# A change to a kernel

A Trainium2 kernel in raw Bass. Each change is traced through the code before it is run; then its result is given, and at the end why.

## The inputs

From the reference program:

~~~python
D_MODEL = 1024
BATCH = 1
SEQ = 256
DEPTH = 2
N_MIXERS = 2
N_CONV_LAYERS = (DEPTH + 1) // 2
N_MLA_LAYERS = DEPTH // 2
N_DENSE_LAYERS = (DEPTH + 1) // 2
N_MOE_LAYERS = DEPTH // 2
CONV_WIDTH = 3
N_HEADS = 8
QK_NOPE_DIM = 128
QK_ROPE_DIM = 64
QK_HEAD_DIM = QK_NOPE_DIM + QK_ROPE_DIM
V_HEAD_DIM = 128
Q_LORA_RANK = 384
KV_LORA_RANK = 256
ROPE_THETA = 10000.0
Q_BLOCK = 128
D_FF_DENSE = 2816
N_EXPERTS = 8
TOP_K = 2
D_FF_EXPERT = 2048
EPS = 1e-6
DEPTH_2 = 1
CHUNK = 64
MEM_LEN = 256
FOX_HEADS = 8
FOX_HEAD_DIM = 64
FOX_WIDTH = FOX_HEADS * FOX_HEAD_DIM
POOL_WIDTH = D_MODEL - FOX_WIDTH
POOL_WINDOWS = (2, 4, 8, 16)
POOL_GROUPS = len(POOL_WINDOWS)
POOL_GROUP_DIM = POOL_WIDTH // POOL_GROUPS
IN_COLS = 3 * FOX_WIDTH + POOL_WIDTH + FOX_HEADS
MEM_HEADS = 4
MEM_HEAD_DIM = 128
MEM_WIDTH = MEM_HEADS * MEM_HEAD_DIM
D_FF = ((-(-8 * D_MODEL // 3) + 255) // 256) * 256
_drawn_inputs = setup_inputs
def setup_inputs(seed=0):
    out = dict(first_inputs(seed))
    for name, value in second_inputs(seed + 1).items():
        if name != "x":
            out[name + "_2"] = value
    return out
def setup_inputs(seed=0):
    import zlib
    import numpy as np
    out = dict(_drawn_inputs(seed))
    spreads = {}
    factors = {'mla_q_a_norm': 8.0,
     'mla_kv_a_norm': 6.504,
     'mla_q_norm': 8.0,
     'mla_k_norm': 7.701,
     'g_q_fox_2': 6.218,
     'g_k_fox_2': 8.0,
     'g_mem_q_2': 8.0,
     'g_mem_kv_2': 8.0,
     'g_q_mem_2': 8.0,
     'g_k_mem_2': 8.0,
     'g_ffn_2': 8.0}
    for name, (base, spread) in spreads.items():
        noise = np.random.default_rng([zlib.crc32(name.encode()), seed]).standard_normal(out[name].shape)
        drawn = base * np.exp(spread * noise) if base else spread * noise
        out[name] = __import__('jax').numpy.asarray(drawn.astype(out[name].dtype))
    for name, factor in factors.items():
        out[name] = (out[name] * factor).astype(out[name].dtype)
    return out
~~~

## The kernel

This version passes the check below. Parts that the changes do not touch are left out, as marked.

~~~python
from contextlib import ExitStack
import concourse.bass as bass
import numpy as np
from concourse import mybir
P = 128
F32 = mybir.dt.float32
F32R = mybir.dt.float32r
I32 = mybir.dt.int32
ALU = mybir.AluOpType
ACT = mybir.ActivationFunctionType
AX = mybir.AxisListType
D = 1024
KD = D // P
T = 2
S = T * P
HALF = 512
# ... lines 17 to 25 left out
HEADS, NOPE, ROPE = 8, 128, 64
QK = NOPE + ROPE
# ... lines 28 to 36 left out
FOX_HEADS, FOX_DIM = 8, 64
FOX = FOX_HEADS * FOX_DIM
WINDOWS = (2, 4, 8, 16)
MEM_HEADS, MEM_DIM = 4, 128
MEM = MEM_HEADS * MEM_DIM
NEG = -1e30
TURNED_JOBS, PUT_JOBS, OVER_JOBS = 6, 5, 7
TURN_BANKS = (2, 3, 6, 7)
GATHER_JOBS = 2
FIRST_PUT = GATHER_JOBS + TURNED_JOBS * (E - 1)
# ... lines 47 to 52 stand in the diff
C_IDENT, C_MASK, C_BEFORE, C_UPTO, C_ONES, C_IOTA, C_FREQ, C_TIE, C_ASIDE, C_SEL = np.cumsum(
    [0, P, P, P, P, P, P, ROPE // 2, E, 2 * T]).tolist()
C_END = C_SEL + FOX_HEADS * P
def shape_constants():
# ... lines 57 to 95 left out
        for c0, n in FF_GROUPS:
# ... lines 97 to 99 left out
    for half in range(2):
# ... lines 101 to 131 left out
        half, q = by_half(j)
# ... lines 133 to 136 left out
def build(nc, A, out, upto=None):
# ... lines 138 to 141 left out
    for chunks in (first, last):
# ... lines 143 to 147 left out
    with ExitStack() as ctx:
        sems = {}
        def sem(name):
            if name not in sems:
                sems[name] = ctx.enter_context(nc.semaphore(name))
            return sems[name]
# ... lines 154 to 161 left out
        xT_hi = sb("xT_hi", [P, KD, S], F32R)
        xT_lo = sb("xT_lo", [P, KD, S], F32R)
# ... lines 164 to 185 left out
        ident = const[:, C_IDENT:C_IDENT + P]
        causal = sb("causal", [P, 2, P], mybir.dt.bfloat16)
        earlier = const[:, C_BEFORE:C_BEFORE + P]
# ... lines 189 to 191 left out
        M = {}
# ... lines 193 to 223 left out
        region(mem=[P, T, D])
# ... lines 225 to 237 left out
        bank = [ctx.enter_context(nc.psum_tensor(f"bank{i}", [P, HALF], F32)) for i in range(8)]
# ... lines 239 to 246 left out
        W1, W2 = Stream("w1", first), Stream("w2", last)
# ... lines 248 to 271 left out
        def split_high(i, e, stream):
# ... lines 273 to 281 left out
            nc.scalar.activation(w_hi[:, slot, :n], raw_of(i, stream)[:, :n], ACT.Copy).then_inc(stream.high, 1)
# ... lines 283 to 298 left out
        def before(part, signal):
            times, by = gives[signal]
            names = list(by)
            return times * sum(by[n] for n in names[:names.index(part)])
# ... lines 303 to 316 left out
        def g(name, k=0):
            return gain[:, GAIN_AT[name] + k:GAIN_AT[name] + k + 1]
# ... lines 319 to 330 left out
        def _(sp):
            sp.dma_start(ident, A["shape_const"][:, :P]).then_inc(sem("loaded_ident"), 16)
# ... lines 333 to 376 left out
            for half in range(2):
                sp.wait_ge(sem("x_updated"), before(parts[-1], "x_updated") + 2 * half + 2)
# ... lines 379 to 383 left out
        def _(pool):
            def small(dst, src, name, scattered=False):
                pool.dma_start(dst, src, allow_slow_non_contiguous=scattered).then_inc(sem("loaded_" + name), 16)
# ... lines 387 to 391 left out
            def load_rows(name, src, n):
                pool.dma_start(rows[at[name]:at[name] + n, :], src).then_inc(sem("loaded_gains"), 16)
            def rows_of(v):
                return v.rearrange("(k p) -> k p", p=P)
            def load_pair(name, src):
                for half in (0, 1):
                    pool.dma_start(rows[at[name]:at[name] + 1, half * FOX_DIM:(half + 1) * FOX_DIM],
                                  src).then_inc(sem("loaded_gains"), 16)
# ... lines 400 to 419 left out
            if "moe" in parts:
# ... lines 421 to 423 left out
                pool.wait_ge(sem("x_updated"), before("mla", "x_updated") + 4)
# ... lines 425 to 440 left out
            if "fox" in parts:
                pool.wait_ge(sem("x_updated"), before("moe", "x_updated") + 4)
# ... lines 443 to 448 left out
                pool.wait_ge(W2.high, 2)
                small(M["mem"][:, :, :], A["mem_2"][0].rearrange("(t p) d -> p t d", p=P), "mem")
                pool.wait_ge(W2.high, 4)
# ... lines 452 to 454 left out
        def _(act):
# ... lines 456 to 459 left out
            def used(w, i):
                w.ahead(i)
                act.wait_ge(w.stream.used, i + 1)
# ... lines 463 to 467 left out
            def norm(p, src, ready, gname, hi, ss, rt, between=None):
                table(ACT.Sqrt)
                for b in range(4):
# ... lines 471 to 477 stand in the diff
                act.wait_ge(sem(ready[1][0]), ready[1][1])
                mean_square(p, src, ss, rt)
            def mean_square(p, src, ss, rt):
                for t in range(T):
                    ins = A_(junk[:, t, :], src[:, t, :], ACT.Square, accum_out=ss[:, t:t + 1])
                    ins.then_inc(sem("squares"), 1)
                act.wait_ge(sem("squares"), before(p, "squares") + T)
                A_(rt[:, :], ss[:, :], ACT.Sqrt, bias=eps[:, :], scale=1.0 / D).then_inc(sem("root"), 1)
            def ffn(p, w):
                first_chunk, hi = start_of[p + "_up"], M[p + "_hi"]
                norm(p, x, x_ready[p], GAIN_OF[p], xT_hi, sumsq, root)
                act.wait_ge(sem("rinv"), before(p, "rinv") + 1)
                turned = 0
                def act_high(group):
                    nonlocal turned
                    for j in range(FF_GROUPS[group][1] // S):
                        act.wait_ge(sem("act_turned"), before(p, "act_turned") + turned + 1)
                        b = 4 + 2 * (group % 2) + j
                        A_(hi[:, 2 * turned:2 * turned + 2, :].rearrange("p k s -> p (k s)"), bank[b][:, :],
                           ACT.Copy).then_inc(sem("act_high"), 1)
# ... lines 498 to 513 left out
            def attention(p, n_heads, blocks, scale, turn, value_part, filler=None, turned=0):
                st, p_, pT = M[p + "_st"], M[p + "_p"], M[p + "_pT"]
                width = blocks[-1][1]
                def exps(h):
                    act.wait_ge(sem("scores_ready"), before(p, "scores_ready") + h + 1)
                    if h >= 2:
                        act.wait_ge(sem("pT_turned"), before(p, "pT_turned") + h - 1)
                    for t, (a, b) in enumerate(blocks):
                        ins = A_(p_[:, h % 2, a:b], bank[SCORE_BANKS[p][h % 2]][:, a:b], ACT.Exp,
                                 bias=st[:, h % 2, 1, t:t + 1], scale=scale(t, h), accum_out=st[:, h % 2, 2, t:t + 1])
                    ins.then_inc(sem("exps_done"), 1)
                def copy_turned(h):
                    act.wait_ge(sem("pT_turned"), before(p, "pT_turned") + h + 1)
                    if h >= 2:
                        act.wait_ge(sem("values_in_psum"), before(p, "values_in_psum") + h - 1)
                    A_(pT[:, h % 2, :], bank[7][:, :width], ACT.Copy).then_inc(sem("pT"), 1)
                def value_high(h):
                    act.wait_ge(sem("values_in_psum"), before(p, "values_in_psum") + h + 1)
                    dst, src = value_part(h, xT_hi)
                    A_(dst, src, ACT.Copy).then_inc(sem("value_high"), 1)
                def filled(h):
                    if filler:
                        filler(h)
                for i in range(-2, n_heads + 1):
                    for stage, h in ((turn, i + 2), (copy_turned, i), (value_high, i - 1), (filled, i), (exps, i + 1)):
                        if 0 <= h < n_heads and not (stage is turn and h < turned):
                            stage(h)
            act.wait_ge(sem("zeroed"), 2)
            act.wait_ge(sem("gains_turned"), 1)
            A_(gain[:, :KD], bank[0][:, :KD], ACT.Copy).then_inc(sem("gains_ready"), 1)
# ... lines 544 to 547 left out
            A_(gain[:, KD:], bank[7][:, KD:N_GAINS], ACT.Copy).then_inc(sem("gains_ready"), 1)
# ... lines 549 to 553 left out
            A_(nsin[:, :, :], sin[:, :, :], ACT.Copy, scale=-1.0).then_inc(sem("rope_tables"), 1)
            act.wait_ge(sem("gains_ready"), 2)
            act.wait_ge(sem("rinv"), before("conv", "rinv") + 1)
# ... lines 557 to 561 left out
            def conv_v_turned(half):
                for j in range(2):
                    act.wait_ge(sem("conv_v_turned"), 2 * half + j + 1)
                    k = 4 * half + 2 * j
                    A_(M["vT"][:, k:k + 2, 2:], bank[4 + j][:, :].rearrange("p (k s) -> p k s", k=2),
                       ACT.Copy).then_inc(sem("conv_vT"), 1)
# ... lines 568 to 585 left out
            if "mla" in parts:
                dn, q, kv, tmp = M["dn"], M["q"], M["kv"], M["tmp"]
                norm("mla", x, x_ready["mla"], GAIN_OF["mla"], xT_hi, sumsq, root)
                act.wait_ge(sem("rinv"), before("mla", "rinv") + 1)
# ... lines 590 to 596 left out
                for j in range(2):
                    used(w1, i + 2 * j + 1)
                    for t in range(T):
                        ins = A_(dn[:, t, j * n:(j + 1) * n], bank[2 * j + t][:, :n], ACT.Copy,
                                 scale=rinv[:, t:t + 1])
# ... lines 602 to 627 left out
                act.wait_ge(sem("mla_k_squares"), HEADS // 2)
                act.wait_ge(sem("mla_k_bias"), 1)
                for t in range(T):
                    ins = A_(M["qk_root"][:, t, HEADS:], M["qk_ss"][:, t, HEADS:], ACT.Sqrt, bias=M["k_bias"][:, t:t + 1],
                             scale=1.0 / QK)
                ins.then_inc(sem("mla_qk_root"), 1)
                w1.ahead(start_of["mla_uq"])
                def turn(h):
                    act.wait_ge(sem("mla_nope_turned"), h + 1)
                    if h >= 2:
                        act.wait_ge(sem("scores_in_psum"), before("mla", "scores_in_psum") + h - 1)
                    A_(M["qkT"][:, h % 2, :S], bank[4][:, :S], ACT.Copy, scale=g("q_nope"))
                    A_(M["qkT"][:, h % 2, S:], bank[4][:, S:], ACT.Copy, scale=g("k_nope")).then_inc(sem("mla_qkT"), 1)
                in_junk = D // QK
                for pair in range(UQ_GROUPS):
                    act.wait_ge(W1.used, start_of["mla_uq"] + pair + 1)
                    for t in range(T):
                        ins = A_(q[:, t, pair * 2 * QK:(pair + 1) * 2 * QK], bank[2 * (pair % 2) + t][:, :2 * QK], ACT.Copy,
                                 scale=M["c_rinv"][:, t:t + 1])
# ... lines 647 to 650 left out
                    for h in (2 * pair, 2 * pair + 1):
                        for t in range(T):
                            at_ = HALF + ((h - in_junk) * T + t) * QK
# ... lines 654 to 665 left out
            if "moe" in parts:
                h_, rt, rc = M["h"], M["rt"], M["rc"]
                act.wait_ge(sem("loaded_router"), 16)
                A_(router_hi[:, :, :], router[:, :, :], ACT.Copy).then_inc(sem("router_high"), 1)
# ... lines 670 to 675 left out
                def job_high(number, b, dst):
                    act.wait_ge(sem("moe_job"), number + 1)
                    A_(dst.rearrange("p k s -> p (k s)"), bank[b][:, :], ACT.Copy).then_inc(sem("moe_job_high"), 1)
# ... lines 679 to 682 left out
                def silu(e, number, quarter):
                    act.wait_ge(W1.used, MOE0 + KD + EXPERT_CHUNKS * e)
                    act.wait_ge(sem("moe_job"), number)
                    A_(M["e_act"][:, quarter, :], bank[quarter][:, :], ACT.Silu).then_inc(sem("moe_silu_done"), 1)
                def expert(e):
# ... lines 688 to 703 left out
                    act.wait_ge(W1.used, MOE0 + EXPERT_CHUNKS + EXPERT_CHUNKS * e)
# ... lines 705 to 708 left out
                def expert_put(e, n, number, job, last):
                    for c in range(EXPERT_CHUNKS):
# ... lines 711 to 717 left out
                        if c == 22:
                            act.wait_ge(W1.used, MOE0 + c + EXPERT_CHUNKS * e)
# ... lines 720 to 723 left out
                            A_(M["y"][:, :HALF], bank[0][:, :], ACT.Copy).then_inc(sem("moe_y"), 1)
                    act.wait_ge(W1.used, MOE0 + EXPERT_CHUNKS + EXPERT_CHUNKS * e)
                    A_(M["y"][:, HALF:], bank[1][:, :], ACT.Copy).then_inc(sem("moe_y"), 1)
                A_(M["y"][:, :], const[:, :D], ACT.Copy, scale=0.0).then_inc(sem("moe_y"), 1)
# ... lines 728 to 742 left out
            if "fox" in parts:
                act.wait_ge(W1.used, MOE0 + E * EXPERT_CHUNKS + over * (E * EXPERT_CHUNKS))
# ... lines 745 to 748 left out
                A_(forget_hi[:, :, :], forget_w[:, :, :], ACT.Copy).then_inc(sem("forget_high"), 1)
                act.wait_ge(sem("rinv"), before("fox", "rinv") + 1)
                for j in range(2):
                    used(w2, 2 * j + 1)
                    for t in range(T):
                        ins = A_(z[:, t, j * HALF:(j + 1) * HALF], bank[2 * j + t][:, :], ACT.Copy,
                                 scale=rinv[:, t:t + 1])
# ... lines 756 to 763 left out
                A_(M["f_root"][:, :, :], M["f_ss"][:, :, :], ACT.Sqrt, bias=eps[:, :], scale=1.0 / FOX_DIM)\
# ... lines 765 to 769 left out
                w2.ahead(start_of["mem_kv"] - 3)
                for k in range(FOX_HEADS // 2):
                    act.wait_ge(sem("fox_pair_turned"), k + 1)
                    if k == 0:
# ... lines 774 to 782 stand in the diff
                    rows_ = slice(FOX_DIM * (h % 2), FOX_DIM * (h % 2 + 1))
                    return o[rows_, h // 2, :], bank[0][rows_, :S]
                def beside(h):
                    if 1 <= h <= len(WINDOWS):
                        act.wait_ge(sem("pool_mapped"), h)
                        A_(xT_hi[:, KD // 2 + h - 1, :], bank[5][:, :S], ACT.Copy, scale=g("pool_scale", h - 1))\
                            .then_inc(sem("pool_high"), 1)
                    if h < len(WINDOWS):
# ... lines 791 to 793 left out
                        A_(M["mixed"][:, :], bank[4][:, :S], ACT.Copy).then_inc(sem("pool_mixed_copied"), 1)
                    if h in SPLIT_BESIDE:
                        w2.ahead(start_of["mem_kv"] + SPLIT_BESIDE.index(h))
                    if h == 5:
                        act.wait_ge(W2.used, start_of["mem_kv"] + 2)
# ... lines 799 to 811 left out
                def turned_pairs(dst, gname, signal, name):
                    for k in range(MEM_HEADS // 2):
                        act.wait_ge(sem(signal), k + 1)
                        A_(dst[:, 2 * k:2 * k + 2, :], bank[4 + k][:, :].rearrange("p (h s) -> p h s", h=2), ACT.Copy,
                           scale=g(gname)).then_inc(sem(name), 1)
                act.wait_ge(sem("mem_k_done"), 1)
                act.wait_ge(sem("value_low"), before("fox", "value_low") + FOX_HEADS)
# ... lines 819 to 823 left out
            if "mem" in parts:
                mq = M["mq"]
                norm("mem", x, x_ready["mem"], GAIN_OF["mem"], xT_hi, sumsq, root)
                act.wait_ge(sem("rinv"), before("mem", "rinv") + 1)
# ... lines 828 to 842 left out
        def _(dve):
# ... lines 844 to 850 left out
            w1, w2 = Splitter(split_low, W1, ENDS1), Splitter(split_low, W2, ENDS2)
            def used(w, i):
                w.ahead(i)
                dve.wait_ge(w.stream.used, i + 1)
            def norm_low(p, gname, lo, hi):
                for b in range(4):
# ... lines 857 to 863 stand in the diff
                dve.wait_ge(sem(of), n)
                V.reciprocal(out_, in_).then_inc(sem(name), 1)
                dve.wait_ge(sem(name), n)
            def norm(p, between=None):
                norm_low(p, GAIN_OF[p], xT_lo, xT_hi)
# ... lines 869 to 871 left out
            def residual(p, w, last_chunk, halves_apart=False):
                if not halves_apart:
                    w.ahead(last_chunk)
                for half in range(2):
                    if halves_apart and half:
                        w.ahead(last_chunk - 1)
                    if half == 0:
                        dve.wait_ge(sem("left_half_summed"), before(p, "left_half_summed") + 1)
                    else:
# ... lines 881 to 887 stand in the diff
                norm(p)
                turned = 0
                def act_low(group):
                    nonlocal turned
                    for j in range(FF_GROUPS[group][1] // S):
# ... lines 893 to 895 left out
                        V.tensor_tensor(lo[:, pair, :].rearrange("p k s -> p (k s)"), bank[b][:, :],
                                        hi[:, pair, :].bitcast(F32).rearrange("p k s -> p (k s)"),
# ... lines 898 to 915 left out
            def attention(p, n_heads, blocks, opposite, turn, value_part, filler=None, turned=0):
                st, p_ = M[p + "_st"], M[p + "_p"]
                def scores(h):
                    dve.wait_ge(sem("scores_in_psum"), before(p, "scores_in_psum") + h + 1)
                    for t, (a, b) in enumerate(blocks):
                        ins = V.tensor_reduce(st[:, h % 2, 0, t:t + 1], bank[SCORE_BANKS[p][h % 2]][:, a:b], AX.X, ALU.max)
                    link(ins)
                    opposite(h, st[:, h % 2, 1, :], st[:, h % 2, 0, :]).then_inc(sem("scores_ready"), 1)
                def probabilities(h):
                    dve.wait_ge(sem("exps_done"), before(p, "exps_done") + h + 1)
                    link(V.reciprocal(st[:, h % 2, 3, :], st[:, h % 2, 2, :]))
                    for t, (a, b) in enumerate(blocks):
                        ins = V.tensor_scalar(p_[:, h % 2, a:b], p_[:, h % 2, a:b], st[:, h % 2, 3, t:t + 1], None,
                                              ALU.mult)
                    ins.then_inc(sem("probs_ready"), 1)
                def value_low(h):
                    dve.wait_ge(sem("value_high"), before(p, "value_high") + h + 1)
                    lo_, src = value_part(h, xT_lo)
                    hi_, _ = value_part(h, xT_hi)
                    V.tensor_tensor(lo_, src, hi_.bitcast(F32), ALU.subtract).then_inc(sem("value_low"), 1)
                def filled(h):
                    if filler:
                        filler(h)
                for i in range(-2, n_heads + 1):
                    for stage, h in ((probabilities, i), (turn, i + 2), (scores, i + 1), (value_low, i - 1),
                                     (filled, i)):
                        if 0 <= h < n_heads and not (stage is turn and h < turned):
                            stage(h)
# ... lines 944 to 1010 left out
            if "mla" in parts:
# ... lines 1012 to 1085 left out
                def turn(h):
# ... lines 1087 to 1092 left out
                    for half in range(2):
                        rows_ = slice(ROPE * half, ROPE * (half + 1))
# ... lines 1095 to 1109 left out
            if "moe" in parts:
# ... lines 1111 to 1233 left out
                def put_add(e, n, half, signal, last=False):
                    if not (last and half == 0):
                        dve.wait_ge(sem("moe_added"), 4 * n + 2 * half)
                    for t in range(T):
                        dve.wait_ge(sem("moe_put"), 4 * n + 2 * half + t + 1)
                        xs = x[:, t, half * HALF:(half + 1) * HALF]
# ... lines 1240 to 1290 left out
                V.memset(M["most"][:, 1:2], 0.0).then_inc(sem("x_updated"), 2)
                put_add(E - 1, over * E, 1, "x_updated")
                dve.wait_ge(sem("x_updated"), before("moe", "x_updated") + 4)
            if "fox" in parts:
# ... lines 1295 to 1307 left out
                for t in range(T):
                    dve.wait_ge(sem("fox_head_squares"), t + 1)
                    V.tensor_reduce(M["f_ss"][:, t, :],
                                    M["fox_tmp"][:, t * 2 * FOX:(t + 1) * 2 * FOX].rearrange("p (h d) -> p h d", h=2 * FOX_HEADS),
                                    AX.X, ALU.add).then_inc(sem("fox_sums"), 1)
# ... lines 1313 to 1340 left out
                def beside(h):
# ... lines 1342 to 1350 left out
                def fox_value(h, o):
                    rows_ = slice(FOX_DIM * (h % 2), FOX_DIM * (h % 2 + 1))
# ... lines 1353 to 1356 left out
                dve.wait_ge(W2.used, start_of["mem_kv"] + 4)
# ... lines 1358 to 1360 left out
                def memory_sums(j):
                    dve.wait_ge(sem("mem_head_squares"), j + 1)
                    V.tensor_reduce(M["mh_ss"][:, j, :, :].rearrange("p t h -> p (t h)"),
                                    M["mem_tmp"][:, :T * MEM].rearrange("p (h d) -> p h d", d=MEM_DIM),
                                    AX.X, ALU.add).then_inc(sem("mem_sums"), 1)
# ... lines 1366 to 1388 left out
        def _(pe):
            mm, turn_ = nc.tensor.matmul, nc.tensor.transpose
# ... lines 1391 to 1394 left out
            def three(dst, a_hi, a_lo, b_hi, b_lo, start, stop):
                mm(dst, a_hi, b_hi, start=start, stop=False)
                mm(dst, a_hi, b_lo, start=False, stop=False)
                return mm(dst, a_lo, b_hi, start=False, stop=stop)
            def tall(w, i, e, xh, xl, k0, kn, n, banks, start, stop, tokens=T, turned_for=None):
                wh, wl = weights(w, i, e)
                for k in range(kn):
                    if turned_for and k % 2 == 0:
                        pe.wait_ge(sem("xT_low"), before(turned_for, "xT_low") + (k0 + k) // 2 + 1)
                    for t in range(tokens):
                        tok = slice(t * P, (t + 1) * P)
# ... lines 1406 to 1408 left out
                ins.then_inc(w.used, 1)
            def wide(w, i, e, xh, xl, k0, banks, start, stop, tokens=T, halves_signal=None):
                wh, wl = weights(w, i, e)
                for half in range(2):
                    for k in range(2):
                        for t in range(tokens):
                            tok = slice(t * P, (t + 1) * P)
# ... lines 1416 to 1420 left out
                ins.then_inc(w.used, 1)
# ... lines 1422 to 1428 left out
            def wide_all(w, name, xh, xl, kn, ready):
                for c in range(kn // 2):
                    ready(c)
                    last_one = c == kn // 2 - 1
                    wide(w, start_of[name] + c, 0, xh, xl, 2 * c, (0, 1, 2, 3), c == 0, last_one,
                         halves_signal="left_half_summed" if last_one else None)
            def out_half(w, i, k0, half, start, stop):
                wh, wl = weights(w, i, 0)
                for k in range(2):
# ... lines 1438 to 1461 stand in the diff
                        pe.wait_ge(sem(ready[b // 2][0]), ready[b // 2][1])
# ... lines 1463 to 1469 stand in the diff
                i, turned = start_of[p + "_up"], 0
                def turn_group(gr):
                    nonlocal turned
                    pe.wait_ge(sem("act_done"), before(p, "act_done") + gr + 1)
                    n = FF_GROUPS[gr][1]
                    for j in range(n // S):
                        if gr >= 2:
                            pe.wait_ge(sem("act_low"), before(p, "act_low") + 2 * (gr - 2) + j + 1)
                        for k in range(2):
                            for t in range(T):
                                c0 = (2 * j + k) * P
# ... lines 1481 to 1497 left out
            def attention(p, n_heads, blocks, turn, score, value, filler=None):
                def probabilities(h):
                    pe.wait_ge(sem("probs_ready"), before(p, "probs_ready") + h + 1)
                    if h:
                        pe.wait_ge(sem("pT"), before(p, "pT") + h)
                    for at_, (a, b) in enumerate(blocks):
                        ins = turn_(bank[7][:, at_ * P:(at_ + 1) * P], M[p + "_p"][:, h % 2, a:b], ident)
                    ins.then_inc(sem("pT_turned"), 1)
                def scores(h):
                    if h >= 2:
                        pe.wait_ge(sem("exps_done"), before(p, "exps_done") + h - 1)
                    score(h, bank[SCORE_BANKS[p][h % 2]])
                def values(h):
                    pe.wait_ge(sem("pT"), before(p, "pT") + h + 1)
                    value(h)
                def filled(h):
                    if filler:
# ... lines 1515 to 1521 stand in the diff
            turn_(bank[0][:, :KD], M["gain_rows"][:KD, :], ident[:KD, :KD]).then_inc(sem("gains_turned"), 1)
            def turn_half(buf, first_bank, name):
                for j in range(2):
                    for k in range(2):
                        for t in range(T):
                            c0 = (2 * j + k) * P
                            ins = turn_(bank[first_bank + j][:, (k * T + t) * P:(k * T + t + 1) * P],
                                        buf[:, t, c0:c0 + P], ident)
                    ins.then_inc(sem(name), 1)
            norm("conv", x, x_ready["conv"])
# ... lines 1532 to 1558 left out
            if "mla" in parts:
# ... lines 1560 to 1580 left out
                for c in range(2):
                    wh, wl = weights(W1, start_of["mla_ukv"] + c, 0)
                    for s in range(2):
                        if c:
                            pe.wait_ge(sem("mla_kv_done"), s + 1)
                        for k in range(KKV):
                            cols = slice(k * D + s * HALF, k * D + (s + 1) * HALF)
                            for t in range(T):
                                tok = slice(t * P, (t + 1) * P)
                                ins = three(bank[2 * s + t][:, :], cth[:, KQ + k, tok], ctl[:, KQ + k, tok],
                                            wh[:, cols], wl[:, cols], k == 0, k == KKV - 1)
                        ins.then_inc(W1.used if s else sem("mla_kv_first"), 1)
# ... lines 1593 to 1597 left out
                def turn(h):
                    pe.wait_ge(sem("mla_heads_ready"), max(h // 2, 1))
                    if h:
                        pe.wait_ge(sem("mla_qkT"), h)
# ... lines 1602 to 1605 left out
                    if h % 2 == 0:
                        if h:
                            pe.wait_ge(sem("mla_ropeT"), h // 2)
# ... lines 1609 to 1614 left out
                def score(h, to):
                    pe.wait_ge(sem("mla_qkT"), h + 1)
                    if h == 0:
                        pe.wait_ge(sem("mla_q_done"), UQ_GROUPS)
                    pe.wait_ge(sem("mla_ropeT"), h // 2 + 1)
                    qk, rq, rk = M["qkT"][:, h % 2, :], M["ropeQ"][:, h // 2 % 2, h % 2, :], M["ropeK"][:, h // 2 % 2, :]
                    for t, (a, keys) in enumerate(((0, P), (P, S))):
                        tok = slice(t * P, (t + 1) * P)
                        mm(to[:, a:a + keys], qk[:, tok], qk[:, S:S + keys], start=True, stop=False)
                        mm(to[:, a:a + keys], rq[:, tok], rk[:, :keys], start=False, stop=False)
                        ins = mm(to[:, a + keys - P:a + keys], causal[:, 0, :], causal[:, 1, :], start=False, stop=True)
                    ins.then_inc(sem("scores_in_psum"), 1)
                def value(h):
                    if h:
                        pe.wait_ge(sem("value_low"), before("mla", "value_low") + h)
                    v = kv[:, :, h * 2 * P + P:(h + 1) * 2 * P]
                    pT = M["mla_pT"][:, h % 2, :]
                    b = bank[1]
# ... lines 1633 to 1640 stand in the diff
                for k in range(KD):
                    pe.wait_ge(sem("xT_low"), before("moe", "xT_low") + k // 2 + 1)
                    ins = three(bank[0][:E, :S], router_hi[:, k, :], router_lo[:, k, :], xT_hi[:, k, :], xT_lo[:, k, :],
                                k == 0, k == KD - 1)
                ins.then_inc(sem("moe_product"), 1)
                pe.wait_ge(sem("moe_product_copied"), 1)
                for t in range(T):
                    ins = turn_(bank[0][:, S + t * E:S + (t + 1) * E], M["logitsT"][:, t * P:(t + 1) * P], ident[:E, :E])
# ... lines 1649 to 1685 left out
                def up(e, together):
                    for k in range(KD - 2):
# ... lines 1688 to 1690 left out
                        ins.then_inc(W1.used, 1)
                    last_two = [(k, weights(W1, MOE0 + KD + k, e)) for k in (KD - 2, KD - 1)]
                    for quarter in range(QUARTERS):
                        for k, (wh, wl) in last_two:
                            ins = product(4 + quarter, k, wh, wl, quarter)
                            if quarter == QUARTERS - 1:
                                ins.then_inc(W1.used, 1)
# ... lines 1698 to 1702 left out
                def expert(e, first):
                    number = first_job(e, TURNED_JOBS)
                    pe.wait_ge(sem("moe_drained"), number)
                    for k in range(KD):
# ... lines 1707 to 1711 left out
                        ins.then_inc(W1.used, 1)
# ... lines 1713 to 1728 left out
                def expert_put(e, n, number, job, last):
                    pe.wait_ge(sem("moe_y"), E + 2 * n)
                    for k in range(KD):
# ... lines 1732 to 1734 left out
                        ins.then_inc(W1.used, 1)
# ... lines 1736 to 1781 left out
            if "fox" in parts:
# ... lines 1783 to 1792 left out
                def forget_product():
                    pe.wait_ge(sem("xT_low"), before("memkv", "xT_low") + 4)
                    pe.wait_ge(sem("forget_low"), 1)
                    for k in range(KD):
                        ins = three(bank[7][:FOX_HEADS, :S], forget_hi[:, k, :], forget_lo[:, k, :], xT_hi[:, k, :],
                                    xT_lo[:, k, :], k == 0, k == KD - 1)
# ... lines 1799 to 1801 left out
                for t in range(T):
                    ins = turn_(bank[7][:, S + t * FOX_HEADS:S + (t + 1) * FOX_HEADS], M["cT"][:FOX_HEADS, t * P:(t + 1) * P],
                                ident[:FOX_HEADS, :FOX_HEADS])
                ins.then_inc(sem("forget_logits"), 1)
# ... lines 1806 to 1817 stand in the diff
                ls = cs[:, 5, :, :]
                mm(b[:, 0:FOX_HEADS], upto_now, ls[:, 0, :], start=True, stop=True)
                mm(b[:, FOX_HEADS:2 * FOX_HEADS], ones, ls[:, 0, :], start=True, stop=False)
                mm(b[:, FOX_HEADS:2 * FOX_HEADS], upto_now, ls[:, 1, :], start=False, stop=True)\
                    .then_inc(sem("forget_sum"), 1)
                pe.wait_ge(sem("forget_sum_copied"), 1)
                for t in range(T):
                    ins = turn_(b[:FOX_HEADS, t * P:(t + 1) * P], cs[:, 0, t, :], ident)
# ... lines 1826 to 1828 left out
                def memory_product(quarter):
                    c, half, for_v = quarter // 2, quarter % 2, quarter // 4
                    wh, wl = weights(W2, start_of["mem_kv"] + c, 0)
                    if quarter == 0:
                        pe.wait_ge(sem("fox_vp_done"), 2)
                    if quarter == 4:
                        pe.wait_ge(sem("pool_low"), len(WINDOWS))
                    for k in (2 * half, 2 * half + 1):
                        row = 4 * (c % 2) + k
                        for t in range(T):
                            tok = slice(t * P, (t + 1) * P)
                            ins = three(bank[2 + 2 * for_v + t][:, :], M["memT_hi"][:, row, tok], M["memT_lo"][:, row, tok],
                                        wh[:, k * HALF:(k + 1) * HALF], wl[:, k * HALF:(k + 1) * HALF],
                                        row == 0, row == KD - 1)
                    if half:
                        ins.then_inc(W2.used, 1)
                def beside(h):
                    if h == 0:
                        pe.wait_ge(sem("fox_vp_done"), 2)
                        pe.wait_ge(sem("loaded_pool"), 32)
                        pe.wait_ge(sem("fox_qkT"), FOX_HEADS // 2)
# ... lines 1850 to 1861 left out
                            .then_inc(sem("pool_mapped"), 1)
                    if h not in (0, 4):
                        memory_product(h if h < 4 else h - 1)
                def early_product(h):
                    if h == 2:
                        memory_product(0)
                def score(h, to):
                    pe.wait_ge(sem("fox_qkT"), h // 2 + 1)
                    qT, kT = M["fqT"][:, h, :], M["fkT"][:, h // 2, :]
                    sel = const[:, C_SEL + h * P:C_SEL + (h + 1) * P]
                    for t, (a, keys) in enumerate(((0, P), (P, S))):
                        mm(to[:, a:a + keys], qT[:, t * P:(t + 1) * P], kT[:, :keys], start=True, stop=False)
                        mm(to[:, a:a + keys], sel, M["cT"][:, :keys], start=False, stop=False)
                        ins = mm(to[:, a + keys - P:a + keys], causal[:, 0, :], causal[:, 1, :], start=False, stop=True)
                    ins.then_inc(sem("scores_in_psum"), 1)
                def value(h):
                    if h:
                        pe.wait_ge(sem("value_low"), before("fox", "value_low") + h)
                    v = z[:, :, 2 * FOX + h // 2 * P:2 * FOX + (h // 2 + 1) * P]
                    b, pT = bank[0], M["fox_pT"][:, h % 2, :]
# ... lines 1882 to 1888 stand in the diff
                            for t in range(T):
                                ins = turn_(bank[4 + k][:, (h * T + t) * P:(h * T + t + 1) * P],
                                            src[:, t, (2 * k + h) * P:(2 * k + h + 1) * P], ident)
                        ins.then_inc(sem(name), 1)
                def before_out(c):
                    pe.wait_ge(sem("value_low"), before("fox", "value_low") + FOX_HEADS)
# ... lines 1895 to 1898 left out
                wide_all(W2, "fox_out", xT_hi, xT_lo, KD, before_out)
            if "mem" in parts:
                mkv, mq = M["mkv"], M["mq"]
                pe.wait_ge(sem("mem_kT"), MEM_HEADS // 2)
# ... lines 1903 to 1906 left out
                def score_m(h, to):
                    pe.wait_ge(sem("mem_qT"), h // 2 + 1)
# ... lines 1909 to 1912 left out
                def value_m(h):
                    if h:
                        pe.wait_ge(sem("value_low"), before("mem", "value_low") + h)
                    pT = M["mem_pT"][:, h % 2, :]
                    for m in range(T):
# ... lines 1918 to 1926 stand in the diff
def layout(inputs):
    const, bands = shape_constants()
    arrays = {n: np.ascontiguousarray(a) for n, a in inputs.items()}
# ... lines 1930 to 1940 left out
~~~

## The check

Each version is built for the chip and then run in the instruction-level simulator with its race detector on. The run must end, and the outputs must be finite and agree with the reference within bounds. A version can fail by a data race, a semaphore race, a deadlock, NaN or inf, wrong values, a read of memory that it has not written, or a refusal by the build. The simulator fills memory that was never written with NaN and refuses most reads of bytes that still belong to an earlier tile.

## Change 1, to the kernel above

~~~diff
--- before.py
+++ after.py
@@ -47,6 +47,10 @@
 FIRST_OVER = FIRST_PUT + PUT_JOBS
 LATENTS = ((0, 1), (3, 4), (2,))
 UQ_GROUPS = HEADS // 2
+NORM_BANKS = {p: (4, 5, 6, 7) for p in ("conv", "ffn1", "mla", "fox", "memkv", "mem")}
+NORM_BANKS |= {p: (6, 7, 4, 5) for p in ("moe", "ffn2")}
+OUT_BANKS = ((0, 2), (4, 5))
+PAIR_BANKS = (4, 5, 6, 4)
 SCORE_BANKS = {"mla": (6, 3), "fox": (6, 1), "mem": (6, 3)}
 MLA_TMP = 5 * 3 * P
 SPLIT_BESIDE = (0, 2, 4)
@@ -471,7 +475,7 @@
                     act.wait_ge(sem("xT_turned"), before(p, "xT_turned") + b + 1)
                     for j in range(2):
                         k = 2 * b + j
-                        ins = A_(hi[:, k, :], bank[4 + b][:, j * S:(j + 1) * S], ACT.Copy, scale=g(gname, k))
+                        ins = A_(hi[:, k, :], bank[NORM_BANKS[p][b]][:, j * S:(j + 1) * S], ACT.Copy, scale=g(gname, k))
                     ins.then_inc(sem("xT_high"), 1)
                 if between:
                     between()
@@ -774,9 +778,9 @@
                         act.wait_ge(sem("fox_cleared"), 3)
                     for half in range(2):
                         rows_ = slice(FOX_DIM * half, FOX_DIM * (half + 1))
-                        A_(M["fqT"][rows_, 2 * k + half, :], bank[4 + k % 2][rows_, :S], ACT.Copy,
+                        A_(M["fqT"][rows_, 2 * k + half, :], bank[PAIR_BANKS[k]][rows_, :S], ACT.Copy,
                            scale=gain[rows_, GAIN_AT["g_q_fox"]:GAIN_AT["g_q_fox"] + 1])
-                    A_(M["fkT"][:, k, :], bank[4 + k % 2][:, S:], ACT.Copy, scale=g("g_k_fox"))\
+                    A_(M["fkT"][:, k, :], bank[PAIR_BANKS[k]][:, S:], ACT.Copy, scale=g("g_k_fox"))\
                         .then_inc(sem("fox_qkT"), 1)
                 w2.ahead(start_of["mem_kv"] - 1)
                 def fox_value(h, o):
@@ -857,7 +861,7 @@
                     dve.wait_ge(sem("xT_high"), before(p, "xT_high") + b + 1)
                     for j in range(2):
                         k = 2 * b + j
-                        ins = V.scalar_tensor_tensor(lo[:, k, :], bank[4 + b][:, j * S:(j + 1) * S], g(gname, k),
+                        ins = V.scalar_tensor_tensor(lo[:, k, :], bank[NORM_BANKS[p][b]][:, j * S:(j + 1) * S], g(gname, k),
                                                      hi[:, k, :].bitcast(F32), ALU.mult, ALU.subtract)
                     ins.then_inc(sem("xT_low"), 1)
             def inverse(of, name, n, out_, in_):
@@ -881,7 +885,8 @@
                         dve.wait_ge(w.stream.used, last_chunk + 1)
                     for t in range(T):
                         xs = x[:, t, half * HALF:(half + 1) * HALF]
-                        V.tensor_tensor(xs, xs, bank[2 * t + half][:, :], ALU.add).then_inc(sem("x_updated"), 1)
+                        b = OUT_BANKS[half][t] if halves_apart else 2 * t + half
+                        V.tensor_tensor(xs, xs, bank[b][:, :], ALU.add).then_inc(sem("x_updated"), 1)
                 dve.wait_ge(sem("x_updated"), before(p, "x_updated") + 4)
             def ffn(p, w):
                 act_, lo, hi = M[p + "_act"], M[p + "_lo"], M[p + "_hi"]
@@ -1438,24 +1443,27 @@
                     for t in range(T):
                         tok = slice(t * P, (t + 1) * P)
                         cols = slice(k * D + half * HALF, k * D + (half + 1) * HALF)
-                        ins = three(bank[2 * t + half][:, :], xT_hi[:, k0 + k, tok], xT_lo[:, k0 + k, tok],
+                        ins = three(bank[OUT_BANKS[half][t]][:, :], xT_hi[:, k0 + k, tok], xT_lo[:, k0 + k, tok],
                                     wh[:, cols], wl[:, cols], start and k == 0, stop and k == 1)
                 return ins
-            def out_beside(p, w):
+            def out_beside(p, w, chunks, right_from, banks_free):
+                def half_of(c, half):
+                    pe.wait_ge(sem("value_low"), before(p, "value_low") + 2 * c + 2)
+                    return out_half(w, start_of[p + "_out"] + c, 2 * c, half, c == 0, c == chunks - 1)
+                def right(c):
+                    if c == 0:
+                        for name, n in banks_free:
+                            pe.wait_ge(sem(name), n)
+                    half_of(c, 1).then_inc(w.used, 1)
                 def beside(h):
                     if h % 2 == 1 and h >= 3:
-                        c = (h - 3) // 2
-                        pe.wait_ge(sem("value_low"), before(p, "value_low") + 2 * c + 2)
-                        out_half(w, start_of[p + "_out"] + c, 2 * c, 0, c == 0, False)
-                return beside
-            def out_rest(p, w, chunks, n_heads):
-                pe.wait_ge(sem("value_low"), before(p, "value_low") + n_heads)
-                first_left = (n_heads - 1 - 3) // 2 + 1
-                for c in range(first_left, chunks):
-                    ins = out_half(w, start_of[p + "_out"] + c, 2 * c, 0, c == 0, c == chunks - 1)
-                ins.then_inc(sem("left_half_summed"), 1)
-                for c in range(chunks):
-                    out_half(w, start_of[p + "_out"] + c, 2 * c, 1, c == 0, c == chunks - 1).then_inc(w.used, 1)
+                        half_of((h - 3) // 2, 0)
+                    if right_from <= h < right_from + chunks - 1:
+                        right(h - right_from)
+                def rest():
+                    half_of(chunks - 1, 0).then_inc(sem("left_half_summed"), 1)
+                    right(chunks - 1)
+                return beside, rest
             def norm(p, src, ready):
                 for b in range(4):
                     if b in (0, 2):
@@ -1463,7 +1471,7 @@
                     for k in (2 * b, 2 * b + 1):
                         for t in range(T):
                             at_ = ((k % 2) * T + t) * P
-                            ins = turn_(bank[4 + b][:, at_:at_ + P], src[:, t, k * P:(k + 1) * P], ident)
+                            ins = turn_(bank[NORM_BANKS[p][b]][:, at_:at_ + P], src[:, t, k * P:(k + 1) * P], ident)
                     ins.then_inc(sem("xT_turned"), 1)
             def ffn(p, w):
                 norm(p, x, x_ready[p])
@@ -1515,7 +1523,7 @@
                         filler(h)
                 for i in range(-2, n_heads + 1):
                     for stage, h in ((turn, i + 2), (scores, i + 1), (filled, i), (values, i - 1), (probabilities, i)):
-                        if 0 <= h < n_heads:
+                        if 0 <= h < n_heads or (stage is filled and h == n_heads):
                             stage(h)
             pe.wait_ge(sem("loaded_ident"), 16)
             pe.wait_ge(sem("loaded_first_gain"), 16)
@@ -1633,8 +1641,9 @@
                     mm(b[:, :S], v[:, 0, :], pT[:, :S], start=True, stop=False)
                     mm(b[:, P:S], v[:, 1, :], pT[:, S:], start=False, stop=True).then_inc(sem("values_in_psum"), 1)
                 CAUSAL = [(0, P), (P, 2 * P), (2 * P, 3 * P)]
-                attention("mla", HEADS, CAUSAL, turn, score, value, out_beside("mla", W1))
-                out_rest("mla", W1, KD // 2, HEADS)
+                beside, rest = out_beside("mla", W1, KD // 2, HEADS - 2, (("mla_qkT", HEADS), ("mla_ropeT", HEADS // 2)))
+                attention("mla", HEADS, CAUSAL, turn, score, value, beside)
+                rest()
             if "moe" in parts:
                 norm("moe", x, x_ready["moe"])
                 pe.wait_ge(sem("router_low"), 1)
@@ -1806,12 +1815,12 @@
                 fox_group(2)
                 pe.wait_ge(sem("fox_heads_ready"), 2)
                 for k in range(FOX_HEADS // 2):
-                    if k >= 2:
-                        pe.wait_ge(sem("fox_qkT"), k - 1)
+                    if k == 3:
+                        pe.wait_ge(sem("fox_qkT"), 1)
                     for j in range(2):
                         for t in range(T):
                             c0 = j * FOX + k * P
-                            ins = turn_(bank[4 + k % 2][:, (j * T + t) * P:(j * T + t + 1) * P], z[:, t, c0:c0 + P], ident)
+                            ins = turn_(bank[PAIR_BANKS[k]][:, (j * T + t) * P:(j * T + t + 1) * P], z[:, t, c0:c0 + P], ident)
                     ins.then_inc(sem("fox_pair_turned"), 1)
                 pe.wait_ge(sem("forget_log"), 1)
                 b = bank[7]
@@ -1882,7 +1891,6 @@
                     mm(b[:, :S], v[:, 0, :], pT[:, :S], start=True, stop=False)
                     mm(b[:, P:S], v[:, 1, :], pT[:, S:], start=False, stop=True).then_inc(sem("values_in_psum"), 1)
                 attention("fox", FOX_HEADS, CAUSAL, early_product, score, value, beside)
-                memory_product(7)
                 def turn_memory(src, name):
                     for k in range(MEM_HEADS // 2):
                         for h in range(2):
@@ -1918,9 +1926,9 @@
                         ins = mm(bank[1][:, :S], mkv[:, m, MEM + h * P:MEM + (h + 1) * P], pT[:, m * S:(m + 1) * S],
                                  start=(m == 0), stop=(m == T - 1))
                     ins.then_inc(sem("values_in_psum"), 1)
-                attention("mem", MEM_HEADS, [(0, P), (S, S + P), (P, S), (S + P, 2 * S)], lambda h: None, score_m, value_m,
-                          out_beside("mem", W2))
-                out_rest("mem", W2, MEM // P // 2, MEM_HEADS)
+                beside, rest = out_beside("mem", W2, MEM // P // 2, MEM_HEADS - 1, (("mem_qT", MEM_HEADS // 2),))
+                attention("mem", MEM_HEADS, [(0, P), (S, S + P), (P, S), (S + P, 2 * S)], lambda h: None, score_m, value_m, beside)
+                rest()
             if "ffn2" in parts:
                 ffn("ffn2", W2)
 N_GAIN_LOADS = len(GAINS) - 1 + 2
~~~

### Trace

1. The hunks, in order.
- New tables: `NORM_BANKS`, `OUT_BANKS = ((0, 2), (4, 5))`, `PAIR_BANKS = (4, 5, 6, 4)`.
- ACT norm, DVE `norm_low` and PE norm read or write `NORM_BANKS[p][b]`. For moe and ffn2 that is 6, 7, 4, 5.
- ACT fox pair copies read `PAIR_BANKS[k]`.
- `residual` reads `OUT_BANKS[half][t]` when `halves_apart`.
- PE `out_half` writes `OUT_BANKS`. `out_beside` is rewritten with a right half inside attention, on `value_low`, `left_half_summed` and `w.used`.
- PE attention calls `filled` once more, at `h == n_heads`.
- mla and mem pass `right_from` and `banks_free`.
- The fox pair transposes use `PAIR_BANKS`, and their wait becomes `if k == 3: pe.wait_ge(sem("fox_qkT"), 1)`.
- The separate `memory_product(7)` is removed.

2. mla output loop, with `right_from` 6 and `chunks` 4. Left: h=3 gives c=0, h=5 gives c=1, h=7 gives c=2, and `rest` gives c=3. Right: h=6, 7, 8 give c=0, 1, 2, and `rest` gives c=3. Every right half follows the left half of its chunk, so `used` rises in chunk order only after both reads of the weights. Start is at c=0 and stop at c=3 for both halves. No chunk is lost or doubled.

3. Can mla hang? At i=6, `right(0)` asks for `mla_qkT` 8 and `mla_ropeT` 4. `scores(7)`, issued just before, already asks for `mla_qkT` 8 and `mla_ropeT` 7//2+1 = 4. At h=7, `half_of(2, 0)` asks for `value_low` 6, which is head 5, whose `values(5)` was issued at i=6. At h=8, `right(2)` asks for the same 6. `rest` asks for 8, after `values(7)` at i=8. No circular wait appears.

4. Are banks 4 and 5 free for mla's right half? ACT reads bank 4 twice per head, and the second copy carries `mla_qkT`; 8 covers the last head. `mla_ropeT` 4 covers the rope transposes, whose bank is in a part left out. Scores use 6 and 3, values use 1, pT uses 7 and the left output uses 0 and 2. None of these meets 4 or 5.

5. mem, with `right_from` 3 and `chunks` 2: h=3 does left 0 and right 0, and h=4 does nothing in `beside`. `rest` does left 1 and right 1. `right(0)` waits for `mem_qT` 2; `turned_pairs` reads bank `4 + k` and increments per pair, so both banks are drained. At h=3 `value_low` 2 concerns heads 0 and 1, whose values were issued by i=2. This closes.

6. Residual and next norm. DVE adds left from banks 0 and 2 after `left_half_summed`, then right from 4 and 5 after `used` reaches `last_chunk + 1`. The next norm writes banks 6 and 7 for b=0, 1 after `ready[0]`, and 4 and 5 for b=2, 3 after `ready[1]`. If those are x_updated counts 2 and 4, the DVE reads of 4 and 5 are over. Bank 6's last exps and bank 7's last pT copy precede the last values, hence `value_low` 8 and the residual. Which parts pass `halves_apart` is left out; a `wide_all` part passing it would read the wrong banks, but the name fits the two `out_half` parts.

7. Readers after the permuted norms: ACT, DVE and PE all index the same table, so columns and banks agree. The router loop waits `xT_low` up to 4, covering all four banks before later moe work.

8. Extra `filled` in fox: `beside(8)` reaches `if h not in (0, 4)` and calls `memory_product(7)`, replacing the removed call. Quarters run 0 by `early_product`, 1, 2, 3 at h=1 to 3, 4, 5, 6 at h=5 to 7, and 7 at h=8. It sums into banks 4 and 5 at c=3 and signals `W2.used`, for which DVE waits after its attention. The order among quarters is unchanged.

9. Fox pairs. k=0 writes bank 4, k=1 bank 5, k=2 bank 6, k=3 bank 4 after `fox_qkT` 1. The first use of bank 6 must follow the memkv norm's readers; `forget_product` waits `before("memkv", "xT_low") + 4`, and DVE's `xT_low` follows ACT's `xT_high` of each block. Its call is left out, but its logits are transposed before the pair loop. The write side of pair 2 closes.

10. Who frees bank 6 after pair 2? ACT reads it three times for k=2 (two `fqT` copies and the `fkT` copy) and then raises `fox_qkT` to 3. The next writer is `score(0, bank[6])`, since `SCORE_BANKS["fox"]` is (6, 1). Its guard is `pe.wait_ge(sem("fox_qkT"), h // 2 + 1)`, which is 1 at h=0. In `scores(h)`, the wait on `exps_done` applies only for h at least 2. So at i=-1 PE may write bank 6 with ACT only past pair 0. Before the change bank 6 held no pair, so 1 was enough.

11. Does another wait order it? After the pair loop PE waits `forget_log`, then `forget_sum_copied`, then runs the turns; lines 1826 to 1828 follow, unseen. The wait for `fox_qkT` 4 is in `beside(0)`, at i=0, after `scores(0)` at i=-1. `early_product` acts only at h=2, also at i=0. On ACT the pair loop is followed directly by `w2.ahead(start_of["mem_kv"] - 1)` and definitions, with no printed forget signal after it. A copy of `cT` by ACT after that loop, or by DVE behind a split that follows it, would give an order; those lines are left out, and no printed line gives one.

12. What a missing order means: the Trainium skill's page on PSUM says a TensorE write and a ScalarE access of one bank and quadrant at once raise a collision, and that PSUM is to be semaphore-guarded by bank and quadrant. Here the score overwrites bank 6 while ACT may still be copying pair 2 queries and keys. The pair 3 wait for `fox_qkT` 1 leaves two pairs of copies, six ACTIVATEs, outstanding at that moment.

13. Weighing: the mla, mem and norm changes close on their waits, with operands legal and bank shapes unchanged. The open place is `score(0)` into bank 6 under `fox_qkT` 1 where 3 is needed. An unseen wait may cover it, but the printed lines leave the accesses unordered. The forecast is a data race on bank 6, with moderate confidence because of the hidden forget lines.

Verdict before the run: it fails with a data race (chance of passing: 42 in 100).

### Result

The version failed with a data race.

~~~text
PsumBankConflict: PSUM bank conflict (core 0): PE WRITE(bank6) and the earlier Activation READ(bank6) both use PSUM bank 6, partitions 0-31, and nothing orders them: the earlier instruction is Activation instruction #607 and engine PE is only synchronized with Activation instructions through #601.
Prior Instruction I-1942 : ACT Activation out=[dt.float32@fkT_set+512:[[1024, 128], [1, 256]]] in=[dt.float32@bank6_set+256:[[512, 128], [1, 256]], 0, dt.float32@gain_set+72:[[103, 128], [1, 1]], 0] func=ActivationFunctionType.Copy  update:S[fox_qkT]++1
Current Instruction I-7986 :  PE Matmult wait:S[fox_qkT]>=1 out=[dt.float32@bank6_set:[[512, 128], [1, 128]]] in=[dt.float32@fkT_set:[[1024, 128], [1, 128]], dt.float32@fqT_set:[[2048, 128], [1, 128]]] start_tensor_calc=True stop_tensor_calc=False tile_size=(128, 128) tile_position=(0, 0) 
~~~

## Trying a fix

Steps 10 and 11 found it: `score(0)`, instruction I-7986, writes `bank6_set` on `S[fox_qkT]>=1`, ordered only through Activation #601, while #607, I-1942, is the k=2 `fkT` copy. A repair can supply count 3. The wait in `score` is the place, since `PAIR_BANKS` and the early pair transposes stay.

~~~diff
--- before.py
+++ after.py
@@ -1876,5 +1876,5 @@
                         memory_product(0)
                 def score(h, to):
-                    pe.wait_ge(sem("fox_qkT"), h // 2 + 1)
+                    pe.wait_ge(sem("fox_qkT"), max(h // 2 + 1, 3))
                     qT, kT = M["fqT"][:, h, :], M["fkT"][:, h // 2, :]
                     sel = const[:, C_SEL + h * P:C_SEL + (h + 1) * P]
~~~

Count 3 arrives with the last ACT read of bank 6 for pair 2, so `score(0)` follows it. PE has issued all four pair transposes by then and ACT needs nothing from the scores to copy them, so no circular wait appears. Bank 4 after pair 3 is covered by the wait for 4 in `beside(0)`. The remaining risk is a second conflict in the earlier right halves or in `beside(8)`, whose neighbours are partly left out; the printed waits seem to close both. Chance of passing: 82 in 100.

The patched version passed the check.

The run confirms that the patched version passes the check; it was not run on a chip. The patch cures the fault: the raised count adds a wait at `score(0)` alone, since PE runs its waits in program order and has passed count 3 by every later head. It gives up the overlap of `score(0)` with the copies of pairs 1 and 2, and keeps every part of the change. That ACT needs nothing from the scores for its copies rests partly on left-out lines.

## Why change 1 failed

The deciding rule is in the message: a TensorE write and a ScalarE read of one bank and quadrant conflict when nothing orders them. The Trainium skill's PSUM page says what this risks on a chip: the two at once raise `PSUM_COLLISION`, and the read mostly returns wrong data. Before the change the pairs alternated on banks 4 and 5, so the first score into bank 6 needed count 1 for its operands alone. A chip would be exposed whenever the two overlap, and also where the score lands first, since ACT would then copy scores in place of pair 2's queries or keys. Nothing in this version prevents either; it was not run on a chip.

The trace in hindsight. The forecast was right, by the real cause. Step 10 decided it. Step 11 found no printed wait that covers the gap, but left the unseen lines after the turns open; the message settles them. Steps 4 and 6 rested on left-out lines for the rope transposes' bank and for which parts pass `halves_apart`; the patched version has the same lines there and passed the check, so the simulator found no fault in them. No second fault showed.

To carry over. When a change moves a temporary into a PSUM bank that a later stage writes, check that the later stage's first write is ordered after the bank's last reader, by that reader's count or by another chain of waits, and not only after the operands it consumes.
